# A change to a kernel

A Trainium2 kernel in raw Bass. Each change is traced through the code before it is run; then its result is given, and at the end why.

## The inputs

From the reference program:

~~~python
D_MODEL = 1024
BATCH = 1
SEQ = 512
DEPTH = 1
DEC_BATCH = 8
DEC_SEQ = 1
PAST_LEN = 4096
PAGE_SIZE = 128
ATT_GROUPS = ((128, 1), (512, 4), (2048, 16))
HEADS_PER_GROUP = 4
HEAD_DIM = 64
N_ATT_GROUPS = len(ATT_GROUPS)
N_ATT_HEADS = N_ATT_GROUPS * HEADS_PER_GROUP
ATT_OUT = HEADS_PER_GROUP * HEAD_DIM
QKV_GROUP = 3 * ATT_OUT
Q_BLOCK = 128
SSM_WIDTH = D_MODEL // 2
SSM_GROUP_CH = 16
SSM_GROUPS = SSM_WIDTH // SSM_GROUP_CH
SSM_STATE = 64
DT_MIN = 1e-3
DT_MAX = 1e-1
MEM_TOKENS = 256
MEM_HEADS = 4
MEM_HEAD_DIM = D_MODEL // 8
MEM_WIDTH = MEM_HEADS * MEM_HEAD_DIM
N_BRANCHES = 3
SSM_COL = N_ATT_GROUPS * QKV_GROUP
MEMQ_COL = SSM_COL + SSM_WIDTH
GATE_COL = MEMQ_COL + MEM_WIDTH
IN_COLS = GATE_COL + N_BRANCHES * D_MODEL
MOE_GROUPS = 4
EXPERTS_PER_GROUP = 8
N_EXPERTS = MOE_GROUPS * EXPERTS_PER_GROUP
TOP_K = 2
D_EXPERT = D_MODEL // 2
MOE_BLOCK = 128
RMS_EPS = 1e-6
kernel_name = 'hybrid_dilated_s5_hmoe_decode_step'
~~~

The reference program's inputs, by name, type and shape:

~~~text
x_prompt: float32 [1, 512, 1024]
x_sample: float32 [8, 1, 1024]
cache_swa0_k: float32 [1, 8, 128, 4, 64]
cache_swa0_v: float32 [1, 8, 128, 4, 64]
cache_swa1_k: float32 [1, 8, 512, 4, 64]
cache_swa1_v: float32 [1, 8, 512, 4, 64]
cache_swa2_k: float32 [1, 8, 2048, 4, 64]
cache_swa2_v: float32 [1, 8, 2048, 4, 64]
cache_mem_k: float32 [1, 8, 256, 4, 128]
cache_mem_v: float32 [1, 8, 256, 4, 128]
state_ssm_re: float32 [1, 8, 32, 64]
state_ssm_im: float32 [1, 8, 32, 64]
mem_prompt: float32 [1, 256, 1024]
norm1: float32 [1, 1024]
w_in: float32 [1, 1024, 6400]
lam_re: float32 [1, 32, 64]
lam_im: float32 [1, 32, 64]
log_dt: float32 [1, 32]
ssm_b_re: float32 [1, 32, 64, 16]
ssm_b_im: float32 [1, 32, 64, 16]
ssm_c_re: float32 [1, 32, 16, 64]
ssm_c_im: float32 [1, 32, 16, 64]
ssm_d: float32 [1, 512]
w_glu: float32 [1, 512, 512]
b_glu: float32 [1, 512]
w_att_out: float32 [1, 256, 1024]
w_ssm_out: float32 [1, 512, 1024]
w_mem_out: float32 [1, 512, 1024]
w_o: float32 [1, 1024, 1024]
norm_mem: float32 [1, 1024]
w_mk: float32 [1, 1024, 512]
w_mv: float32 [1, 1024, 512]
norm2: float32 [1, 1024]
w_grp: float32 [1, 1024, 4]
b_grp: float32 [1, 4]
w_exp: float32 [1, 1024, 32]
b_exp: float32 [1, 32]
w1: float32 [1, 32, 1024, 512]
w3: float32 [1, 32, 1024, 512]
w2: float32 [1, 32, 512, 1024]
norm_f: float32 [1024]
~~~

## The kernel

This version passes the check below. Parts that the changes do not touch are left out, as marked.

~~~python
from contextlib import ExitStack
import concourse.bass as bass
import numpy as np
from concourse import mybir
F32 = mybir.dt.float32
U32 = mybir.dt.uint32
I32 = mybir.dt.int32
ALU = mybir.AluOpType
ACT = mybir.ActivationFunctionType
AX = mybir.AxisListType.X
P = 128
D = 1024
KT = D // P
SEQ, NB = 512, 8
TOK = SEQ + NB
HALF = TOK // 2
NCLS = 4
WINDOWS = (128, 512, 2048)
DILS = (1, 4, 16)
NG, NH, DH = 3, 4, 64
ATT = NH * DH
SSMW, SG, SCH, SST = 512, 32, 16, 64
NJ = SG * SST // P
CH = 8
NCH = SEQ // CH
YC = NCH + NB
XC = YC + NB
LEVELS = 6
MEM, MH, MD = 256, 4, 128
NE, NGRP, EPG, FE = 32, 4, 8, 512
FT = FE // P
CAP = 64
MAXP = -(-TOK // CAP)
NT = 5
ROWS = (P, P, P, P, NB)
EPS = 1e-6
BIG = 1e30
ATT_SCALE = DH ** -0.5
MEM_SCALE = MD ** -0.5
TWO_PI = 2 * np.pi
ROUND = 1.5 * 2.0 ** 23
PI_A = 6.28125
PI_B = float(np.float32(np.floor((TWO_PI - PI_A) * 2 ** 22) / 2 ** 22))
PI_C = float(np.float32(TWO_PI - PI_A - PI_B))
T_QKV, T_MQ = 4, 22
N_PROJ, N_MEMT, N_GATE = 26, 8, 24
N_FIRST = N_PROJ + N_MEMT
KB = 256
XN = 13
PROJ = 30
RING = 83
S5 = 91
MK = 187
TOTAL_KB = 207
WBUF = (S5 + 48, S5)
CONSTS = (("ident", P), ("triu", P), ("ones", P), ("smask", CH), ("esel", NB), ("rev4", NGRP),
          ("rev32", NE), ("yrow", NE), ("slot", CAP), ("tokid", NT), ("valid", NT),
          ("passes", MAXP), ("decbias", NG * P), ("eps", 1))
NCONST = sum(n for _, n in CONSTS)
def slope(h):
    return float(2.0 ** (-8.0 * (h + 1) / (NG * NH)))
def wait_from(eng, s, n):
    if n > 0:
        eng.wait_ge(s, n)
def build(nc, t):
    with ExitStack() as ctx:
        arena = ctx.enter_context(nc.sbuf_tensor("arena", [P, TOTAL_KB * KB], F32))
        bank = ctx.enter_context(nc.psum_tensor("bank", [P, 8, 512], F32))
        gather_rows = ctx.enter_context(nc.sbuf_tensor("gather_rows", [CAP, NE], U32))
        gather_cur = ctx.enter_context(nc.sbuf_tensor("gather_cur", [CAP, 2], U32))
        y_rows = ctx.enter_context(nc.sbuf_tensor("y_rows", [P, 2, NT], U32))
        n_pass = ctx.enter_context(nc.sbuf_tensor("n_pass", [1, 1], I32))
        def sem(name):
            return ctx.enter_context(nc.semaphore(name))
        def view(lo, dims):
            n = int(np.prod(dims))
            assert lo + n <= TOTAL_KB * KB, (lo, dims)
            v = arena[:, lo:lo + n]
            if len(dims) > 1:
                names = "abcd"[:len(dims)]
                v = v.rearrange(f"p ({' '.join(names)}) -> p {' '.join(names)}",
                                **dict(zip(names, dims)))
            return v
        def at(kb, *dims):
            return view(int(round(kb * KB)), dims)
        top = [0]
        def keep(*dims):
            v = view(top[0], dims)
            top[0] += int(np.prod(dims))
            assert top[0] <= XN * KB
            return v
# ... lines 92 to 96 left out
        ident, ones, eps_ap = c["ident"], c["ones"], c["eps"]
# ... lines 98 to 151 left out
        pr = at(work + 3, 6 * P)
        prT = at(MK, 6 * P)
        pm = [at(work, MEM), at(work + 1, MEM)]
        pmT = [at(MK + 4, MEM), at(MK + 5, MEM)]
        slot_k = [at(PROJ + 40, NG, 2, P), at(PROJ + 47, NG, 2, P)]
        slot_mk = [at(PROJ + 43, MH, MEM), at(PROJ + 50, MH, MEM)]
# ... lines 158 to 169 left out
        w_att, w_ssm, w_mem = at(PROJ, 2, D), at(PROJ + 8, 4, D), at(PROJ + 24, 4, D)
        w_o = [at(XN, 4, D), at(MK, 4, D)]
        x_rows = at(PROJ + 40, NT, D)
        h_rows = at(PROJ, NT, D)
        hn_rows = at(PROJ + 20, NT, D)
        gain2 = at(MK + 16, D)
        gain_f = at(XN + 12, D)
        hnT = [at(XN, KT, P), at(XN + 4, KT, P)]
        rtop = [0]
        def rt(*dims):
            v = view((PROJ + 40) * KB + rtop[0], dims)
            rtop[0] += int(np.prod(dims))
            assert rtop[0] <= 12 * KB
            return v
# ... lines 184 to 188 left out
        mtok = [rt(NT, NE), rt(NT, NE)]
        chosen, count, over = rt(NT, NE), rt(NE), rt(MAXP)
        slotk = [rt(NT), rt(NT)]
        gatek = [rt(NT), rt(NT)]
        row0 = [rt(NT), rt(NT)]
        inpass = [rt(NT), rt(NT)]
        gate_now = [rt(NT), rt(NT)]
        row_now = [rt(NT), rt(NT)]
        hot = [rt(NT, CAP), rt(NT, CAP)]
        wb = [(at(b, KT, FE), at(b + 16, KT, FE), at(b + 32, FT, D)) for b in WBUF]
        xg = [at(MK, D), at(MK + 4, D)]
        xgT = [at(MK + 8, KT, CAP), at(MK + 10, KT, CAP)]
        hT = [at(MK + 12, FT, CAP), at(MK + 13, FT, CAP)]
        sg = [at(MK + 14, FT, CAP), at(MK + 15, FT, CAP)]
        y_sb = [at(XN, D), at(XN + 4, D)]
        yk = [[at(PROJ + 20 + 8 * b + 4 * k, D) for k in range(2)] for b in range(2)]
        fin = [at(PROJ + 52 + 4 * b, D) for b in range(2)]
        names = ("cst", "ssmp", "x", "mem", "win0", "win1", "small", "wglu", "dist0", "kdec0", "kdec1",
                 "vdec0", "vdec1", "wout", "wo", "xr", "gain2", "gainf", "dt", "lrdt", "trig", "sq", "ss",
                 "rms", "xn", "mn", "tile", "evac", "vchain", "achain", "cplx", "job", "jobfree", "toep",
                 "ucomb", "sprev", "states", "yadd", "z", "ssm", "krows", "kout", "krest", "out", "S", "T", "nmax",
                 "exp", "pn", "PT", "ptc", "O", "oc", "gevac", "mS", "mnmax", "mexp", "mpn", "mPT", "mptc",
                 "mO", "moc", "dprod", "dkdone", "dcopy", "drow", "dnmax", "dexp", "dpd", "dback", "dbackc",
                 "dvdone", "doc", "Pj", "Pfree", "merged", "wo_mm", "h", "hss", "hrms", "hn", "hnout", "ht",
                 "hnT", "lg", "gmax", "gexp", "chosen", "rank", "rtab", "npass", "hot", "idxmm", "idx", "xg0",
                 "xg1", "cur", "xt", "xc", "gu", "sg", "hT", "y", "yc", "yo0", "yo1", "w13_0", "w13_1", "w2_0",
                 "w2_1", "yk0", "yk1", "fsum", "fadd", "yrow", "fss", "frms", "fin", "fout0", "fout1")
        s = {n: sem("s_" + n) for n in names + ("held",)}
        block = ctx.enter_context(nc.Block())
        class Jobs:
            def __init__(self):
                self.n = 0
            def take_pe(self, pe):
                wait_from(pe, s["jobfree"], self.n - 3)
                self.n += 1
                return bank[:, 4 + (self.n - 1) % 4, :]
            def take_act(self, act):
                act.wait_ge(s["job"], self.n + 1)
                self.n += 1
                return bank[:, 4 + (self.n - 1) % 4, :]
        J_ST = NJ * 2 // 4
        J_K = SG // 4
        J_UC = 4 * CH // 4
        J_U = -(-SG // 6)
        J_X = 2 * 3
        J_Y = SG // 4
        J_YT = 4 * 2
        J_GLU = 4 * 2
        E_ST = J_ST
        E_K = E_ST + J_K
        E_UC = E_K + J_UC
        E_U = E_UC + J_U
        E_X = E_U + J_X
        E_Y = E_X + J_Y
        E_YT = E_Y + J_YT
        E_GLU = E_YT + J_GLU
        J_KV = NG * 2 * NCLS
        E_KV = E_GLU + J_KV
        E_KVD = E_KV + NG
        E_MEM = E_KVD + 4
        KV = [(g, kv, r) for g in range(NG) for kv in (0, 1) for r in range(NCLS)]
        @block.sync
        def _(sp):
            sp.dma_start(ssm_in, t["ssm_in"]).then_inc(s["ssmp"], 16)
            sp.dma_start(xn, t["xT"]).then_inc(s["x"], 16)
            sp.dma_start(cst, t["consts"]).then_inc(s["cst"], 16)
            with sp.Fori(0, (N_FIRST + N_GATE) // 2) as i2:
                for u in range(2):
                    sp.wait_ge(s["tile"], i2 * 2 + (u + 1))
                    sp.dma_start(ring[u], t["w_stream"][bass.ds(i2 * 2 + u, 1)].rearrange(
                        "o p k c -> (o p) k c")).then_inc(s[f"win{u}"], 16)
            sp.wait_ge(s["moc"], 4 * MH)
            for b in range(2):
# ... lines 262 to 280 left out
            sp.dma_start(w_o[0], t["w_o"][:, 0:4, :]).then_inc(s["wo"], 16)
            sp.wait_ge(s["krest"], 16 * (2 * NG + 2))
            sp.dma_start(w_o[1], t["w_o"][:, 4:8, :]).then_inc(s["wo"], 16)
            sp.wait_ge(s["dvdone"], NB)
            for T in range(4):
                sp.dma_start(x_rows[:, T, :], t["x_prompt"].rearrange("(a r) c -> r a c", r=NCLS)[T]
                             ).then_inc(s["xr"], 16)
            sp.dma_start(x_rows[0:NB, 4, :], t["x_sample"]).then_inc(s["xr"], 16)
            sp.dma_start(gain2, t["norm2"].partition_broadcast(P)).then_inc(s["gain2"], 16)
            sp.wait_ge(s["wo_mm"], NT)
            sp.dma_start(gain_f, t["norm_f"].partition_broadcast(P)).then_inc(s["gainf"], 16)
            for T in range(NT):
                sp.wait_ge(s["hn"], T + 1)
                sp.dma_start(t["hn_dram"][T * P:T * P + ROWS[T], :], hn_rows[0:ROWS[T], T, :]
                             ).then_inc(s["hnout"], 16)
            sp.wait_ge(s["npass"], 1)
            n_p = sp.value_load(n_pass[0:1, 0:1], min_val=1, max_val=MAXP)
            with sp.Fori(0, n_p) as p:
                with sp.Fori(0, NE // 2) as e2:
                    for u in range(2):
                        w1, w3, w2 = wb[u]
                        e = e2 * 2 + u
                        for w, name in ((w1, "w1"), (w3, "w3")):
                            if name == "w1":
                                sp.wait_ge(s["gu"], p * NE + e2 * 2 + (u + 1))
                            sp.dma_start(w, t[name][bass.ds(e, 1)].rearrange(
                                "o (k p) f -> p (o k) f", p=P)).then_inc(s[f"w13_{u}"], 16)
                        sp.wait_ge(s["y"], p * NE + e2 * 2 + (u + 1))
                        sp.dma_start(w2, t["w2"][bass.ds(e, 1)].rearrange(
                            "o (f p) d -> p (o f) d", p=P)).then_inc(s[f"w2_{u}"], 16)
            for T in range(NT):
                sp.wait_ge(s["fin"], T + 1)
                if T < 4:
                    sp.dma_start(t["y_prompt"].rearrange("(a r) c -> r a c", r=NCLS)[T], fin[T % 2]
                                 ).then_inc(s[f"fout{T % 2}"], 16)
                else:
                    sp.dma_start(t["y_sample"], fin[T % 2][0:NB, :]).then_inc(s[f"fout{T % 2}"], 16)
            sp.wait_ge(s["fout0"], 3 * 16)
            sp.wait_ge(s["fout1"], 2 * 16)
        @block.gpsimd
        def _(pool):
# ... lines 322 to 328 left out
            pool.wait_ge(s["tile"], 2 + 2)
            with pool.Fori(0, NB) as b:
                for g in range(NG):
                    n = (WINDOWS[g] - 1) * ATT
                    for kv in "kv":
                        src = t[f"cache_swa{g}_{kv}"][bass.ds(b, 1)].rearrange("o m c -> o (m c)")
                        dst = t[f"sample_swa{g}_{kv}"][bass.ds(b, 1)].rearrange("o m c -> o (m c)")
                        pool.dma_start(dst[:, 0:n].rearrange("o (q x) -> (o q) x", q=16),
                                       src[:, ATT:ATT + n].rearrange("o (q x) -> (o q) x", q=16)
# ... lines 338 to 342 left out
            for k in range(CH):
                lo = (k % NCLS) * P + k // NCLS
                pool.tensor_copy(ucomb[:, :, k, 0:NCH], proj[:, 0:4, lo:lo + P - 1:2]).then_inc(s["ucomb"], 1)
            pool.tensor_copy(ucomb[:, :, 0, NCH:YC], proj[:, 0:4, SEQ:TOK]).then_inc(s["ucomb"], 1)
            pool.tensor_copy(ucomb[:, :, CH - 1, YC:XC], proj[:, 0:4, SEQ:TOK]).then_inc(s["ucomb"], 1)
# ... lines 348 to 372 left out
            pool.wait_ge(s["npass"], 1)
            n_p = pool.value_load(n_pass[0:1, 0:1], min_val=1, max_val=MAXP)
            with pool.Fori(0, n_p) as p:
                pool.wait_ge(s["idx"], p + 1)
                pool.sem_inc(s["held"], 1)
                with pool.Fori(0, NE // 2) as e2:
                    for u in range(2):
                        pool.wait_ge(s["xt"], p * NE + e2 * 2 + (u + 1))
                        pool.tensor_copy(gather_cur[:, u:u + 1], gather_rows[:, bass.ds(e2 * 2 + u, 1)]
                                         ).then_inc(s["cur"], 1)
                        pool.wait_ge(s["cur"], p * NE + e2 * 2 + (u + 1))
                        pool.sem_inc(s["held"], 1)
                        pool.indirect_dma_start(
                            out=xg[u][0:CAP, :], out_offset=None, in_=t["hn_dram"],
                            in_offset=bass.IndirectOffsetOnAxis(ap=gather_cur[:, u:u + 1], axis=0)
                        ).then_inc(s[f"xg{u}"], 16)
                for u in range(2):
                    pool.wait_ge(s[f"yo{u}"], p * (16 * NE // 2) + (16 * NE // 2 + 16))
                pool.wait_ge(s["yrow"], p * 2 + 2)
                for T in range(NT):
                    pool.wait_ge(s["fsum"], p * NT + (NT + T - 1 if T >= 2 else NT))
                    pool.sem_inc(s["held"], 1)
                    for k in range(2):
                        pool.indirect_dma_start(
                            out=yk[T % 2][k][0:ROWS[T], :], out_offset=None, in_=t["y_dram"],
                            in_offset=bass.IndirectOffsetOnAxis(ap=y_rows[0:ROWS[T], k, T:T + 1], axis=0)
                        ).then_inc(s[f"yk{T % 2}"], 16)
            pool.wait_ge(s["kout"], 16 * (2 * NG))
            pool.wait_ge(s["krest"], 16 * (2 * NG + 2))
            pool.wait_ge(s["out"], 16 * (2 + 2 * NG * NB))
        @block.tensor
        def _(pe):
            pe.sem_inc(s["tile"], 2)
            pe.sem_inc(s["gu"], 2)
            pe.sem_inc(s["y"], 2)
            pe.sem_inc(s["xt"], 2)
            pe.wait_ge(s["cst"], 16)
            for k in range(KT):
                pe.wait_ge(s["sq"], k + 1)
                for h in range(2):
                    last = pe.matmul(bank[:, h, 0:HALF], ones, sq[:, k, h * HALF:(h + 1) * HALF],
                                     start=k == 0, stop=k == KT - 1)
            last.then_inc(s["ss"], 1)
            for k in range(KT):
                pe.wait_ge(s["sq"], KT + k + 1)
                last = pe.matmul(bank[:, 6, 0:MEM], ones, sqm[:, k, :], start=k == 0, stop=k == KT - 1)
            last.then_inc(s["ss"], 1)
            pe.wait_ge(s["xn"], KT)
            with pe.Fori(0, N_PROJ // 2) as i2:
                for u in range(2):
                    pe.wait_ge(s[f"win{u}"], i2 * 16 + 16)
# ... lines 424 to 430 left out
            pe.wait_ge(s["mn"], KT)
            with pe.Fori(0, N_MEMT // 2) as i2:
                for u in range(2):
                    pe.wait_ge(s[f"win{u}"], i2 * 16 + 16 * (N_PROJ // 2 + 1))
# ... lines 435 to 441 left out
            for ri in range(2):
                for j4 in range(NJ // 4):
                    b = jobs.take_pe(pe)
                    for q in range(4):
                        last = pe.transpose(b[:, q * P:(q + 1) * P], ba[:, ri, j4 * 4 + q], ident)
                    last.then_inc(s["job"], 1)
            pe.wait_ge(s["cplx"], 2)
# ... lines 449 to 530 left out
            def gate_tile(i):
                wait_from(pe, s["gevac"], i)
                n = N_FIRST + i
                pe.wait_ge(s[f"win{n % 2}"], 16 * (n // 2 + 1))
                for k in range(KT):
                    for h in range(2):
                        last = pe.matmul(bank[:, h, 0:HALF], ring[n % 2][:, k, :],
                                         xn[:, k, h * HALF:(h + 1) * HALF], start=k == 0, stop=k == KT - 1)
                last.then_inc(s["tile"], 1)
            def scores(it):
                r, h = divmod(it, NH)
                o, q = 64 * (h % 2), h // 2
                wait_from(pe, s["T"], it)
                for g in range(NG):
                    keys = proj[o:o + 64, T_QKV + 6 * g + 2 + q, 0:SEQ] if g == 0 else \
                        proj[o:o + 64, T_QKV + 6 * g + 2 + q, r * P:(r + 1) * P]
                    out = bank[:, 2, :] if g == 0 else bank[:, 3, (g - 1) * P:g * P]
                    last = pe.matmul(out, proj[o:o + 64, T_QKV + 6 * g + q, r * P:(r + 1) * P], keys,
                                     start=True, stop=True)
                last.then_inc(s["S"], 1)
# ... lines 551 to 572 left out
            def mem_scores(it):
                r, h = divmod(it, MH)
                wait_from(pe, s["mexp"], it - 1)
                pe.matmul(bank[:, 2 + it % 2, 0:MEM], proj[:, T_MQ + h, r * P:(r + 1) * P], mkv[:, h, :],
                          start=True, stop=True).then_inc(s["mS"], 1)
# ... lines 578 to 673 left out
            pe.wait_ge(s["wo"], 32)
            pe.wait_ge(s["merged"], KT)
            for T in range(NT):
                if T == 4:
                    pe.wait_ge(s["h"], 1)
                b0 = (2 * T + 6) % 8
                for half in range(2):
                    for k in range(KT):
                        last = pe.matmul(bank[0:ROWS[T], b0 + half, :], gates[:, 3 * k, T * P:T * P + ROWS[T]],
                                         w_o[k // 4][:, k % 4, half * 512:(half + 1) * 512],
                                         start=k == 0, stop=k == KT - 1)
                last.then_inc(s["wo_mm"], 1)
            pe.wait_ge(s["h"], NT)
            for T in range(NT):
# ... lines 688 to 690 left out
                for k in range(KT):
                    last = pe.transpose(bank[:, 2 * (T % 2) + k // 4, k % 4 * P:k % 4 * P + n],
                                        hn_rows[0:n, T, k * P:(k + 1) * P], ident[0:n, 0:n])
                last.then_inc(s["ht"], 1)
                pe.wait_ge(s["hnT"], T + 1)
# ... lines 696 to 708 left out
            pe.wait_ge(s["npass"], 1)
            n_p = pe.value_load(n_pass[0:1, 0:1], min_val=1, max_val=MAXP)
            with pe.Fori(0, n_p) as p:
                pe.wait_ge(s["hot"], p + 1)
                for k in range(2):
                    for T in range(NT):
                        last = pe.matmul(bank[0:CAP, 7, 0:NE], hot[k][:, T, :], mtok[k][:, T, :],
                                         start=k == 0 and T == 0, stop=k == 1 and T == NT - 1)
                last.then_inc(s["idxmm"], 1)
                pe.wait_ge(s["idx"], p + 1)
                pe.sem_inc(s["held"], 1)
                with pe.Fori(0, NE // 2) as e2:
                    for u in range(2):
                        w1, w3, w2 = wb[u]
                        step = p * NE + e2 * 2
                        loads = p * (NE // 2) + e2
                        pe.wait_ge(s[f"xg{u}"], loads * 16 + 16)
                        pe.wait_ge(s["xc"], step + (u + 1))
                        pe.sem_inc(s["held"], 1)
                        for k in range(KT):
                            last = pe.transpose(bank[:, u, k * CAP:(k + 1) * CAP], xg[u][0:CAP, k * P:(k + 1) * P],
                                                ident[0:CAP, 0:CAP])
                        last.then_inc(s["xt"], 1)
                        pe.wait_ge(s["xc"], step + (u + 3))
                        pe.wait_ge(s["hT"], step + (u + 1))
                        pe.wait_ge(s[f"w13_{u}"], loads * 32 + 32)
                        for i, w in enumerate((w1, w3)):
                            for f in range(FT):
                                for k in range(KT):
                                    lo = (i * FT + f) * CAP
                                    last = pe.matmul(bank[:, 2 + u, lo:lo + CAP], w[:, k, f * P:(f + 1) * P],
                                                     xgT[u][:, k, :], start=k == 0, stop=k == KT - 1)
                        last.then_inc(s["gu"], 1)
                        pe.wait_ge(s["hT"], step + (u + 3))
                        pe.wait_ge(s["yc"], step + (u + 1))
                        pe.wait_ge(s[f"w2_{u}"], loads * 16 + 16)
                        for half in range(2):
                            for f in range(FT):
                                last = pe.matmul(bank[0:CAP, 4 + 2 * u + half, :], hT[u][:, f, :],
                                                 w2[:, f, half * 512:(half + 1) * 512],
                                                 start=f == 0, stop=f == FT - 1)
                        last.then_inc(s["y"], 1)
                pe.wait_ge(s["yc"], p * NE + (NE + 2))
        @block.scalar
        def _(act):
            act.sem_inc(s["evac"], 2)
            act.sem_inc(s["yc"], 2)
            for u in range(2):
                act.sem_inc(s[f"yo{u}"], 16)
            act.wait_ge(s["ssmp"], 16)
            act.activation(par[:, 0], ssm_in[:, 2], ACT.Exp).then_inc(s["dt"], 1)
# ... lines 760 to 770 left out
            act.activation(rmsm, bank[:, 6, 0:MEM], ACT.Sqrt, bias=eps_ap, scale=1.0 / D).then_inc(s["rms"], 1)
            with act.Fori(0, N_PROJ // 2) as i2:
                for u in range(2):
                    act.wait_ge(s["tile"], i2 * 2 + (u + 3))
                    dst = proj[:, bass.ds(i2 * 2 + u, 1), :].rearrange("p o (h t) -> p (o h) t", h=2)
                    act.activation(dst, bank[:, 2 * u:2 * u + 2, 0:HALF], ACT.Copy).then_inc(s["evac"], 1)
            with act.Fori(0, N_MEMT // 2) as i2:
                for u in range(2):
                    act.wait_ge(s["tile"], i2 * 2 + (N_PROJ + u + 3))
                    act.activation(mkv[:, bass.ds(i2 * 2 + u, 1), :].rearrange("p o t -> p (o t)"),
                                   bank[:, 2 * u, 0:MEM], ACT.Copy).then_inc(s["evac"], 1)
            jobs = Jobs()
            for ri in range(2):
                for j4 in range(NJ // 4):
                    b = jobs.take_act(act)
                    act.activation(state_in[:, ri, j4 * 4:j4 * 4 + 4, :].rearrange("p a b -> p (a b)"), b, ACT.Copy
                                   ).then_inc(s["jobfree"], 1)
            for j4 in range(NJ // 4):
                for odd in range(2):
                    b = jobs.take_act(act)
                    act.activation(kern[:, odd, j4 * 4:j4 * 4 + 4, :].rearrange("p a b -> p (a b)"), b, ACT.Copy
                                   ).then_inc(s["jobfree"], 1)
            for ct in range(4):
# ... lines 794 to 842 left out
            for g, kv, r in KV:
# ... lines 844 to 846 left out
                dst = k_rows[g % 2][:, r, :] if kv == 0 else v_rows[:, g, r, :]
                act.activation(dst, b[:, 0:ATT], ACT.Copy).then_inc(s["jobfree"], 1)
                if r == NCLS - 1:
                    act.wait_ge(s["jobfree"], jobs.n)
# ... lines 851 to 857 left out
            for kv in (1, 0):
                for m in range(2):
                    b = jobs.take_act(act)
                    act.activation((mv_rows if kv else mk_rows)[:, m, :], b, ACT.Copy).then_inc(s["jobfree"], 1)
                act.wait_ge(s["jobfree"], jobs.n)
                act.sem_inc(s["krows"], 1)
            def gate_out(i):
                act.wait_ge(s["tile"], 2 + N_FIRST + i + 1)
                act.activation(gates[:, i, :].rearrange("p (h t) -> p h t", h=2), bank[:, 0:2, 0:HALF], ACT.Exp,
                               scale=-1.0).then_inc(s["gevac"], 1)
            act.wait_ge(s["kout"], 16 * (2 * NG))
            for it in range(NCLS * NH):
# ... lines 870 to 876 left out
                act.activation(prT[:, 0:512], bank[:, 4, :], ACT.Copy)
                act.activation(prT[:, 512:768], bank[:, 5, 0:256], ACT.Copy).then_inc(s["ptc"], 1)
            for it in range(NCLS * MH):
                act.wait_ge(s["mnmax"], it + 1)
# ... lines 881 to 889 left out
                wait_from(act, s["mO"], it - 1)
                act.activation(pmT[it % 2], bank[:, 4 + it % 2, 0:MEM], ACT.Copy).then_inc(s["mptc"], 1)
            act.wait_ge(s["dnmax"], 2)
            act.activation(dsc[0:64].rearrange("p a b -> p (a b)"), dsc[0:64].rearrange("p a b -> p (a b)"),
# ... lines 894 to 897 left out
            act.wait_ge(s["dback"], 1)
            act.activation(dpT.rearrange("p a b -> p (a b)"), bank[:, 4, 0:NG * 64], ACT.Copy).then_inc(s["dbackc"], 1)
            act.activation(dmT.rearrange("p a b -> p (a b)"), bank[:, 5, 0:64], ACT.Copy).then_inc(s["dbackc"], 1)
            act.activation(dpn[0:NB].rearrange("p a b -> p (a b)"), bank[0:NB, 7, 0:NG * 64], ACT.Copy
                           ).then_inc(s["dbackc"], 1)
            for T in range(NT):
# ... lines 904 to 912 left out
            for T in range(NT):
# ... lines 914 to 918 left out
                act.activation(hnT[T % 2][:, 0:4, 0:n],
                               bank[:, 2 * (T % 2), :].rearrange("p (k a) -> p k a", k=4)[:, :, 0:n], ACT.Copy)
                act.activation(hnT[T % 2][:, 4:8, 0:n],
                               bank[:, 2 * (T % 2) + 1, :].rearrange("p (k a) -> p k a", k=4)[:, :, 0:n],
                               ACT.Copy).then_inc(s["hnT"], 1)
            act.wait_ge(s["gmax"], 1)
            act.activation(ex4.rearrange("p a b -> p (a b)"), ex4.rearrange("p a b -> p (a b)"), ACT.Exp
                           ).then_inc(s["gexp"], 1)
            act.wait_ge(s["gmax"], 2)
            act.activation(r5[5], r5[4], ACT.Exp).then_inc(s["gexp"], 1)
            act.wait_ge(s["npass"], 1)
            act.wait_ge(s["lg"], NT)
            n_p = act.value_load(n_pass[0:1, 0:1], min_val=1, max_val=MAXP)
            with act.Fori(0, n_p) as p:
                with act.Fori(0, NE // 2) as e2:
                    for u in range(2):
                        step = p * NE + e2 * 2
                        act.wait_ge(s["gu"], step + (u + 3))
                        act.wait_ge(s["hT"], step + (u + 1))
                        act.activation(sg[u].rearrange("p a b -> p (a b)"), bank[:, 2 + u, 0:FT * CAP], ACT.Silu
                                       ).then_inc(s["sg"], 1)
                        act.wait_ge(s["y"], step + (u + 3))
                        act.wait_ge(s[f"yo{u}"], (p * (NE // 2) + e2) * 16 + 16)
                        for half in range(2):
                            last = act.activation(y_sb[u][0:CAP, half * 512:(half + 1) * 512],
                                                  bank[0:CAP, 4 + 2 * u + half, :], ACT.Copy)
                        last.then_inc(s["yc"], 1)
                        act.wait_ge(s["yc"], step + (u + 3))
                        act.wait_ge(s["fsum"], p * NT + NT)
                        act.dma_start(t["y_slots"][bass.ds(e2 * 2 + u, 1)].rearrange("a c d -> (a c) d"),
                                      y_sb[u][0:CAP, :]).then_inc(s[f"yo{u}"], 16)
            for T in range(NT):
                n = ROWS[T]
                act.wait_ge(s["fsum"], n_p * NT + (T + 1))
                if T >= 2:
                    act.wait_ge(s[f"fout{T % 2}"], 16 * (T // 2))
                act.activation(fin[T % 2][0:n, :], h_rows[0:n, T, :], ACT.Square,
                               accum_out=stat[0:n, 42 + T:43 + T]).then_inc(s["fss"], 1)
                act.wait_ge(s["fss"], T + 1)
                act.activation(stat[0:n, 47 + T:48 + T], stat[0:n, 42 + T:43 + T], ACT.Sqrt, bias=eps_ap[0:n],
                               scale=1.0 / D).then_inc(s["frms"], 1)
        @block.vector
        def _(dve):
            TT, TS, STT = dve.tensor_tensor, dve.tensor_scalar, dve.scalar_tensor_tensor
            chain = [0]
            def then(*ins):
                for i in ins:
                    i.then_inc(s["vchain"], 1)
                chain[0] += len(ins)
                dve.wait_ge(s["vchain"], chain[0])
            dve.sem_inc(s["xc"], 2)
            dve.sem_inc(s["hT"], 2)
            dve.sem_inc(s["fsum"], NT)
            lr, li, dt = ssm_in[:, 0], ssm_in[:, 1], par[:, 0]
            lrdt, mag, ang, red, s1, sh = (par[:, i] for i in range(1, 7))
            dve.wait_ge(s["ssmp"], 16)
            dve.wait_ge(s["dt"], 1)
            TT(lrdt, lr, dt, ALU.mult).then_inc(s["lrdt"], 1)
            then(TT(ang, li, dt, ALU.mult))
            kk = par[:, 7]
            then(TS(kk, ang, 1.0 / TWO_PI, ROUND, ALU.mult, ALU.add))
# ... lines 980 to 1029 left out
            def ri(x, *idx):
                return [x[(slice(None), i) + idx] for i in range(2)]
            def wide(x, axis, shape):
                return x.unsqueeze(axis).to_broadcast([P] + list(shape))
# ... lines 1034 to 1097 left out
            def o_copy(it):
                r, h = divmod(it, NH)
                o = 64 * (h % 2)
                dve.wait_ge(s["O"], it + 1)
                dve.tensor_copy(attT[o:o + 64, h // 2, r * P:(r + 1) * P], bank[o:o + 64, 6, 0:P]
                                ).then_inc(s["oc"], 1)
# ... lines 1104 to 1124 left out
            def mo_copy(it):
                r, h = divmod(it, MH)
                dve.wait_ge(s["mO"], it + 1)
                dve.tensor_copy(memT[:, h, r * P:(r + 1) * P], bank[:, 6 + it % 2, 0:P]).then_inc(s["moc"], 1)
# ... lines 1129 to 1146 left out
            for half in range(2):
                dve.tensor_copy(ds_k[:, :, half * 32:half * 32 + 16],
                                bank[:, 1 + half, 0:NG * 64].rearrange("p (g r) -> p g r", g=NG)
                                [:, :, half * 32:half * 32 + 16]).then_inc(s["dcopy"], 1)
            dve.tensor_copy(ds_m.rearrange("p a b -> p (a b)"), bank[:, 3, 0:64]).then_inc(s["dcopy"], 1)
            dve.wait_ge(s["drow"], 1)
# ... lines 1153 to 1168 left out
            for g in range(NG):
                TS(dpd[0:64, g, :], ident[0:64, 0:64], dsc[0:64, g, P:P + 1], None, ALU.mult).then_inc(s["dpd"], 1)
            dve.wait_ge(s["dvdone"], NB)
            dve.tensor_copy(attT[:, :, SEQ:TOK], bank[:, 6, 0:16].rearrange("p (q b) -> p q b", q=2)
# ... lines 1173 to 1175 left out
            for j in range(KT):
# ... lines 1177 to 1184 left out
                then(TT(gates[:, 3 * j, :], gates[:, 3 * j, :], gates[:, 3 * j + 1, :], ALU.add))
                TT(gates[:, 3 * j, :], gates[:, 3 * j, :], gates[:, 3 * j + 2, :], ALU.add).then_inc(s["merged"], 1)
            dve.wait_ge(s["xr"], 16 * NT)
            for T in range(NT):
# ... lines 1189 to 1209 left out
            def over5(x, n):
                return x.unsqueeze(1).to_broadcast([P, NT, n])
            def first_max(out, x, mx, key, rev, n, kbest):
                then(dve.tensor_reduce(mx, x, AX, ALU.max))
                then(TT(key, x, wide(mx, 2, (NT, n)), ALU.is_equal))
                then(TT(key, key, over5(rev, n), ALU.mult))
                then(dve.tensor_reduce(kbest, key, AX, ALU.max))
                then(TT(out, over5(rev, n), wide(kbest, 2, (NT, n)), ALU.is_equal))
# ... lines 1218 to 1251 left out
            dve.wait_ge(s["npass"], 1)
            n_p = dve.value_load(n_pass[0:1, 0:1], min_val=1, max_val=MAXP)
            with dve.Fori(0, n_p) as p:
                for k in range(2):
                    TT(hot[k], over5(c["slot"], CAP), wide(slotk[k], 2, (NT, CAP)), ALU.is_equal
                       ).then_inc(s["rtab"], 1)
                dve.wait_ge(s["rtab"], p * 12 + 2)
                dve.sem_inc(s["hot"], 1)
                for k in range(2):
                    dve.tensor_reduce(inpass[k], hot[k], AX, ALU.add).then_inc(s["rtab"], 1)
                    TT(row_now[k], row0[k], slotk[k], ALU.add).then_inc(s["rtab"], 1)
                dve.wait_ge(s["rtab"], p * 12 + 6)
                for k in range(2):
                    TT(row_now[k], row_now[k], inpass[k], ALU.mult).then_inc(s["rtab"], 1)
                    TT(gate_now[k], gatek[k], inpass[k], ALU.mult).then_inc(s["rtab"], 1)
                    TS(slotk[k], slotk[k], -float(CAP), None, ALU.add).then_inc(s["rtab"], 1)
                dve.wait_ge(s["rtab"], p * 12 + 12)
                for k in range(2):
                    dve.tensor_copy(y_rows[:, k, :], row_now[k]).then_inc(s["yrow"], 1)
                dve.wait_ge(s["idxmm"], p + 1)
                dve.tensor_copy(gather_rows[:, :], bank[0:CAP, 7, 0:NE]).then_inc(s["idx"], 1)
                with dve.Fori(0, NE // 2) as e2:
                    for u in range(2):
                        step = p * NE + e2 * 2
                        dve.wait_ge(s["xt"], step + (u + 3))
                        dve.wait_ge(s["gu"], step + (u + 1))
                        dve.tensor_copy(xgT[u].rearrange("p a b -> p (a b)"), bank[:, u, :]).then_inc(s["xc"], 1)
                        dve.wait_ge(s["sg"], step + (u + 1))
                        dve.wait_ge(s["y"], step + (u + 1))
                        TT(hT[u].rearrange("p a b -> p (a b)"), sg[u].rearrange("p a b -> p (a b)"),
                           bank[:, 2 + u, FT * CAP:2 * FT * CAP], ALU.mult).then_inc(s["hT"], 1)
                for T in range(NT):
                    n = ROWS[T]
                    per = 96 if T % 2 == 0 else 64
                    dve.wait_ge(s[f"yk{T % 2}"], p * per + 32 * (T // 2 + 1))
                    STT(out=h_rows[0:n, T, :], in0=yk[T % 2][0][0:n, :], scalar=gate_now[0][0:n, T:T + 1],
                        in1=h_rows[0:n, T, :], op0=ALU.mult, op1=ALU.add).then_inc(s["fadd"], 1)
                    dve.wait_ge(s["fadd"], p * NT + (T + 1))
                    STT(out=h_rows[0:n, T, :], in0=yk[T % 2][1][0:n, :], scalar=gate_now[1][0:n, T:T + 1],
                        in1=h_rows[0:n, T, :], op0=ALU.mult, op1=ALU.add).then_inc(s["fsum"], 1)
# ... lines 1292 to 1298 left out
def shape_constants():
    c = {}
    i = np.arange(P)
    c["ident"] = np.eye(P)
    c["triu"] = (i[:, None] < i[None, :])
    c["ones"] = np.ones((P, P))
# ... lines 1305 to 1310 left out
    c["rev4"] = np.tile(NGRP - np.arange(NGRP), (P, 1))
    c["rev32"] = np.tile(NE - np.arange(NE), (P, 1))
    c["yrow"] = np.tile(np.arange(NE) * CAP, (P, 1))
    c["slot"] = np.tile(np.arange(CAP), (P, 1))
    c["tokid"] = i[:, None] + P * np.arange(NT)[None, :]
    c["valid"] = c["tokid"] < TOK
    c["passes"] = np.tile(CAP * np.arange(MAXP), (P, 1))
# ... lines 1318 to 1337 left out
def kernel(**inputs):
# ... lines 1339 to 1342 left out
    def feat(w):
        return w.reshape(-1, P, w.shape[-1]).transpose(1, 0, 2)
    def states(x):
        lead = x.shape[:-2]
        y = x.reshape(lead + (NJ, P))
        return np.moveaxis(y, -1, 0)
# ... lines 1349 to 1391 left out
    for name, x in a.items():
        x = np.ascontiguousarray(x)
        arrays["in_" + name] = x
        t[name] = nc.dram_tensor("in_" + name, x.shape, F32, kind="ExternalInput").ap()
    for name, shape in outs.items():
        t[name] = nc.dram_tensor("out_" + name, shape, F32, kind="ExternalOutput").ap()
    t["hn_dram"] = nc.dram_tensor("hn_dram", (TOK, D), F32).ap()
    t["y_dram"] = nc.dram_tensor("y_dram", (NE * CAP, D), F32).ap()
# ... lines 1400 to 1403 left out
    def swa(kind, g, kv):
        x = o[f"{kind}_swa{g}_{kv}"]
        return x.reshape(1, 1 if kind == "prompt" else NB, -1, NH, DH)
    def st_p(i):
        return np.ascontiguousarray(o["st_prompt"][:, i].T).reshape(1, 1, SG, SST)
    def st_d(i):
        return np.ascontiguousarray(o["st_dec"][:, i].transpose(2, 1, 0)).reshape(1, NB, SG, SST)
# ... lines 1411 to 1417 left out
~~~

## The check

Each version is built for the chip and then run in the instruction-level simulator with its race detector on. The run must end, and the outputs must be finite and agree with the reference within bounds. A version can fail by a data race, a semaphore race, a deadlock, NaN or inf, wrong values, a read of memory that it has not written, or a refusal by the build. The simulator fills memory that was never written with NaN and refuses most reads of bytes that still belong to an earlier tile.

## Change 1, to the kernel above

~~~diff
--- before.py
+++ after.py
@@ -195,12 +195,13 @@
         gate_now = [rt(NT), rt(NT)]
         row_now = [rt(NT), rt(NT)]
         hot = [rt(NT, CAP), rt(NT, CAP)]
-        wb = [(at(b, KT, FE), at(b + 16, KT, FE), at(b + 32, FT, D)) for b in WBUF]
+        wb = [(at(b, 2, KT, FE), at(b + 32, 2, 2, D)) for b in WBUF]
         xg = [at(MK, D), at(MK + 4, D)]
         xgT = [at(MK + 8, KT, CAP), at(MK + 10, KT, CAP)]
-        hT = [at(MK + 12, FT, CAP), at(MK + 13, FT, CAP)]
-        sg = [at(MK + 14, FT, CAP), at(MK + 15, FT, CAP)]
-        y_sb = [at(XN, D), at(XN + 4, D)]
+        hT = [at(MK + 12, 2, P), at(MK + 13, 2, P)]
+        sg = [at(MK + 14, FE // 2), at(MK + 15, FE // 2)]
+        hidden = [at(MK + 16, FE // 2), at(MK + 17, FE // 2)]
+        y_sb = [at(XN, D // 2), at(XN + 2, D // 2)]
         yk = [[at(PROJ + 20 + 8 * b + 4 * k, D) for k in range(2)] for b in range(2)]
         fin = [at(PROJ + 52 + 4 * b, D) for b in range(2)]
         names = ("cst", "ssmp", "x", "mem", "win0", "win1", "small", "wglu", "dist0", "kdec0", "kdec1",
@@ -211,7 +212,7 @@
                  "mO", "moc", "dprod", "dkdone", "dcopy", "drow", "dnmax", "dexp", "dpd", "dback", "dbackc",
                  "dvdone", "doc", "Pj", "Pfree", "merged", "wo_mm", "h", "hss", "hrms", "hn", "hnout", "ht",
                  "hnT", "lg", "gmax", "gexp", "chosen", "rank", "rtab", "npass", "hot", "idxmm", "idx", "xg0",
-                 "xg1", "cur", "xt", "xc", "gu", "sg", "hT", "y", "yc", "yo0", "yo1", "w13_0", "w13_1", "w2_0",
+                 "xg1", "cur", "xt", "xc", "gu", "sg", "hid", "ht2", "hT", "y", "yc", "yo0", "yo1", "w13_0", "w13_1", "w2_0",
                  "w2_1", "yk0", "yk1", "fsum", "fadd", "yrow", "fss", "frms", "fin", "fout0", "fout1")
         s = {n: sem("s_" + n) for n in names + ("held",)}
         block = ctx.enter_context(nc.Block())
@@ -249,6 +250,15 @@
         KV = [(g, kv, r) for g in range(NG) for kv in (0, 1) for r in range(NCLS)]
         @block.sync
         def _(sp):
+            def load_expert(u, e, n):
+                w13, w2 = wb[u]
+                sp.wait_ge(s["gu"], n * 2 + 2)
+                for i, name in enumerate(("w1", "w3")):
+                    sp.dma_start(w13[:, i], t[name][bass.ds(e, 1)].rearrange(
+                        "o (p k) f -> p (o k) f", p=P)).then_inc(s[f"w13_{u}"], 16)
+                sp.wait_ge(s["y"], n * 2 + 2)
+                sp.dma_start(w2, t["w2"][bass.ds(e, 1)].rearrange(
+                    "o (q p j) d -> p (o q) j d", q=2, p=P)).then_inc(s[f"w2_{u}"], 16)
             sp.dma_start(ssm_in, t["ssm_in"]).then_inc(s["ssmp"], 16)
             sp.dma_start(xn, t["xT"]).then_inc(s["x"], 16)
             sp.dma_start(cst, t["consts"]).then_inc(s["cst"], 16)
@@ -287,27 +297,25 @@
                              ).then_inc(s["xr"], 16)
             sp.dma_start(x_rows[0:NB, 4, :], t["x_sample"]).then_inc(s["xr"], 16)
             sp.dma_start(gain2, t["norm2"].partition_broadcast(P)).then_inc(s["gain2"], 16)
+            sp.wait_ge(s["merged"], KT)
+            load_expert(0, 0, 0)
             sp.wait_ge(s["wo_mm"], NT)
+            load_expert(1, 1, 1)
             sp.dma_start(gain_f, t["norm_f"].partition_broadcast(P)).then_inc(s["gainf"], 16)
             for T in range(NT):
                 sp.wait_ge(s["hn"], T + 1)
                 sp.dma_start(t["hn_dram"][T * P:T * P + ROWS[T], :], hn_rows[0:ROWS[T], T, :]
                              ).then_inc(s["hnout"], 16)
+            with sp.Fori(0, NE // 2 - 1) as e2:
+                for u in range(2):
+                    load_expert(u, e2 * 2 + (u + 2), e2 * 2 + (u + 2))
             sp.wait_ge(s["npass"], 1)
             n_p = sp.value_load(n_pass[0:1, 0:1], min_val=1, max_val=MAXP)
-            with sp.Fori(0, n_p) as p:
-                with sp.Fori(0, NE // 2) as e2:
-                    for u in range(2):
-                        w1, w3, w2 = wb[u]
-                        e = e2 * 2 + u
-                        for w, name in ((w1, "w1"), (w3, "w3")):
-                            if name == "w1":
-                                sp.wait_ge(s["gu"], p * NE + e2 * 2 + (u + 1))
-                            sp.dma_start(w, t[name][bass.ds(e, 1)].rearrange(
-                                "o (k p) f -> p (o k) f", p=P)).then_inc(s[f"w13_{u}"], 16)
-                        sp.wait_ge(s["y"], p * NE + e2 * 2 + (u + 1))
-                        sp.dma_start(w2, t["w2"][bass.ds(e, 1)].rearrange(
-                            "o (f p) d -> p (o f) d", p=P)).then_inc(s[f"w2_{u}"], 16)
+            with sp.If(n_p > 1):
+                with sp.Fori(1, n_p) as p:
+                    with sp.Fori(0, NE // 2) as e2:
+                        for u in range(2):
+                            load_expert(u, e2 * 2 + u, p * NE + e2 * 2 + u)
             for T in range(NT):
                 sp.wait_ge(s["fin"], T + 1)
                 if T < 4:
@@ -403,9 +411,10 @@
         @block.tensor
         def _(pe):
             pe.sem_inc(s["tile"], 2)
-            pe.sem_inc(s["gu"], 2)
-            pe.sem_inc(s["y"], 2)
+            pe.sem_inc(s["gu"], 4)
+            pe.sem_inc(s["y"], 4)
             pe.sem_inc(s["xt"], 2)
+            pe.sem_inc(s["ht2"], 2)
             pe.wait_ge(s["cst"], 16)
             for k in range(KT):
                 pe.wait_ge(s["sq"], k + 1)
@@ -719,35 +728,42 @@
                 pe.sem_inc(s["held"], 1)
                 with pe.Fori(0, NE // 2) as e2:
                     for u in range(2):
-                        w1, w3, w2 = wb[u]
+                        w13, w2 = wb[u]
                         step = p * NE + e2 * 2
                         loads = p * (NE // 2) + e2
                         pe.wait_ge(s[f"xg{u}"], loads * 16 + 16)
                         pe.wait_ge(s["xc"], step + (u + 1))
                         pe.sem_inc(s["held"], 1)
                         for k in range(KT):
-                            last = pe.transpose(bank[:, u, k * CAP:(k + 1) * CAP], xg[u][0:CAP, k * P:(k + 1) * P],
+                            last = pe.transpose(bank[:, u, k * CAP:(k + 1) * CAP], xg[u][0:CAP, k:D:KT],
                                                 ident[0:CAP, 0:CAP])
                         last.then_inc(s["xt"], 1)
                         pe.wait_ge(s["xc"], step + (u + 3))
+                        pe.wait_ge(s["hid"], step + (u + 1))
+                        pe.wait_ge(s[f"w13_{u}"], loads * 32 + 32)
+                        for k in range(KT):
+                            for q in range(2):
+                                last = pe.matmul(bank[64 * q:64 * q + CAP, 2 + u, :].rearrange("p (i f) -> p i f", i=2),
+                                                 xgT[u][:, k, :], w13[:, :, k, q * FE // 2:(q + 1) * FE // 2],
+                                                 start=k == 0, stop=k == KT - 1)
+                                if k == KT - 1:
+                                    last.then_inc(s["gu"], 1)
                         pe.wait_ge(s["hT"], step + (u + 1))
-                        pe.wait_ge(s[f"w13_{u}"], loads * 32 + 32)
-                        for i, w in enumerate((w1, w3)):
-                            for f in range(FT):
-                                for k in range(KT):
-                                    lo = (i * FT + f) * CAP
-                                    last = pe.matmul(bank[:, 2 + u, lo:lo + CAP], w[:, k, f * P:(f + 1) * P],
-                                                     xgT[u][:, k, :], start=k == 0, stop=k == KT - 1)
-                        last.then_inc(s["gu"], 1)
+                        pe.wait_ge(s["hid"], step + (u + 3))
+                        for j in range(2):
+                            last = pe.transpose(bank[:, 4 + u, j * P:(j + 1) * P], hidden[u][:, j:FE // 2:2], ident)
+                        last.then_inc(s["ht2"], 1)
                         pe.wait_ge(s["hT"], step + (u + 3))
                         pe.wait_ge(s["yc"], step + (u + 1))
                         pe.wait_ge(s[f"w2_{u}"], loads * 16 + 16)
-                        for half in range(2):
-                            for f in range(FT):
-                                last = pe.matmul(bank[0:CAP, 4 + 2 * u + half, :], hT[u][:, f, :],
-                                                 w2[:, f, half * 512:(half + 1) * 512],
+                        for f in range(FT):
+                            for q in range(2):
+                                last = pe.matmul(bank[64 * q:64 * q + CAP, 6 + u, :],
+                                                 hT[u][:, f % 2, f // 2 * CAP:(f // 2 + 1) * CAP],
+                                                 w2[:, f // 2, f % 2, q * 512:(q + 1) * 512],
                                                  start=f == 0, stop=f == FT - 1)
-                        last.then_inc(s["y"], 1)
+                                if f == FT - 1:
+                                    last.then_inc(s["y"], 1)
                 pe.wait_ge(s["yc"], p * NE + (NE + 2))
         @block.scalar
         def _(act):
@@ -933,20 +949,16 @@
                 with act.Fori(0, NE // 2) as e2:
                     for u in range(2):
                         step = p * NE + e2 * 2
-                        act.wait_ge(s["gu"], step + (u + 3))
-                        act.wait_ge(s["hT"], step + (u + 1))
-                        act.activation(sg[u].rearrange("p a b -> p (a b)"), bank[:, 2 + u, 0:FT * CAP], ACT.Silu
-                                       ).then_inc(s["sg"], 1)
-                        act.wait_ge(s["y"], step + (u + 3))
+                        act.wait_ge(s["gu"], p * (2 * NE) + e2 * 4 + (2 * u + 6))
+                        act.wait_ge(s["hid"], step + (u + 1))
+                        act.activation(sg[u], bank[:, 2 + u, 0:FE // 2], ACT.Silu).then_inc(s["sg"], 1)
+                        act.wait_ge(s["y"], p * (2 * NE) + e2 * 4 + (2 * u + 6))
                         act.wait_ge(s[f"yo{u}"], (p * (NE // 2) + e2) * 16 + 16)
-                        for half in range(2):
-                            last = act.activation(y_sb[u][0:CAP, half * 512:(half + 1) * 512],
-                                                  bank[0:CAP, 4 + 2 * u + half, :], ACT.Copy)
-                        last.then_inc(s["yc"], 1)
+                        act.activation(y_sb[u], bank[:, 6 + u, :], ACT.Copy).then_inc(s["yc"], 1)
                         act.wait_ge(s["yc"], step + (u + 3))
                         act.wait_ge(s["fsum"], p * NT + NT)
-                        act.dma_start(t["y_slots"][bass.ds(e2 * 2 + u, 1)].rearrange("a c d -> (a c) d"),
-                                      y_sb[u][0:CAP, :]).then_inc(s[f"yo{u}"], 16)
+                        act.dma_start(t["y_slots"][bass.ds(e2 * 2 + u, 1)].rearrange(
+                            "a c (q d) -> (a q) c d", q=2), y_sb[u]).then_inc(s[f"yo{u}"], 16)
             for T in range(NT):
                 n = ROWS[T]
                 act.wait_ge(s["fsum"], n_p * NT + (T + 1))
@@ -967,6 +979,7 @@
                 chain[0] += len(ins)
                 dve.wait_ge(s["vchain"], chain[0])
             dve.sem_inc(s["xc"], 2)
+            dve.sem_inc(s["hid"], 2)
             dve.sem_inc(s["hT"], 2)
             dve.sem_inc(s["fsum"], NT)
             lr, li, dt = ssm_in[:, 0], ssm_in[:, 1], par[:, 0]
@@ -1274,12 +1287,15 @@
                     for u in range(2):
                         step = p * NE + e2 * 2
                         dve.wait_ge(s["xt"], step + (u + 3))
-                        dve.wait_ge(s["gu"], step + (u + 1))
+                        dve.wait_ge(s["gu"], p * (2 * NE) + e2 * 4 + (2 * u + 2))
                         dve.tensor_copy(xgT[u].rearrange("p a b -> p (a b)"), bank[:, u, :]).then_inc(s["xc"], 1)
                         dve.wait_ge(s["sg"], step + (u + 1))
-                        dve.wait_ge(s["y"], step + (u + 1))
-                        TT(hT[u].rearrange("p a b -> p (a b)"), sg[u].rearrange("p a b -> p (a b)"),
-                           bank[:, 2 + u, FT * CAP:2 * FT * CAP], ALU.mult).then_inc(s["hT"], 1)
+                        dve.wait_ge(s["ht2"], step + (u + 1))
+                        TT(hidden[u], sg[u], bank[:, 2 + u, FE // 2:FE], ALU.mult).then_inc(s["hid"], 1)
+                        dve.wait_ge(s["ht2"], step + (u + 3))
+                        dve.wait_ge(s["y"], p * (2 * NE) + e2 * 4 + (2 * u + 2))
+                        dve.tensor_copy(hT[u].rearrange("p a b -> p (a b)"), bank[:, 4 + u, 0:2 * P]
+                                        ).then_inc(s["hT"], 1)
                 for T in range(NT):
                     n = ROWS[T]
                     per = 96 if T % 2 == 0 else 64
~~~

### Trace

1. Hunks in order.
 - Views: `wb` becomes (w13 [P,2,8,512], w2 [P,2,2,1024]). `hT`, `sg` and `y_sb` are reshaped, and `hidden` is new at MK+16 and MK+17.
 - Names: `hid` and `ht2` are added.
 - SP: `load_expert` is new. Experts 0 and 1 load early after `merged` and `wo_mm`, the rest of pass 0 before `npass`, and later passes under `sp.If(n_p > 1)`.
 - PE: initial `gu` and `y` become 4, `ht2` 2. Strided transposes, up matmuls on two partition halves of bank 2+u, transposes into bank 4+u, and down matmuls on two halves of bank 6+u.
 - ACT: Silu over 256 columns, one copy to `y_sb`, and a reshaped store.
 - DVE: initial `hid` 2, product into `hidden`, then a copy to `hT`.

2. Space in KB. wb[0] starts at 139: w13 is 8192 floats (32 KB) to 171, and w2 is 4096 floats to 187. wb[1] is 91 to 139. `hT` is 256 floats at 199 and 200, `sg` at 201 and 202, `hidden` at 203 and 204, inside the 207 limit. `y_sb` is 13-15 and 15-17. All are disjoint from `xg` (187-195) and `xgT` (195-199). `hidden` overlays `gain2` (203-207), whose consumer is the hn stage. DVE reaches the expert loop only through `xt`, hence the gather and `npass`, well after hn. `y_sb` overlays `hnT`, and ACT holds `act.wait_ge(s["lg"], NT)` before the loop.

3. Is the feature order consistent? Load "o (p k) f -> p (o k) f" puts weight row 8p+k at [p,k]. The transpose takes `xg[u][0:CAP, k:D:KT]`, columns k, k+8, ..., 128 of them, so output partition p is feature 8p+k. These agree for k=0, 3, 7. Eight blocks of 64 columns fill the 512 of bank u.

4. Up matmul: out `bank[64q:64q+64, 2+u]` is viewed [64,2,256]; rhs is w13[:, :, k, 256q:256q+256], shape [128,2,256]; N is 512, one bank. Row 64q+c then holds w1 columns 256q.. in 0:256 and w3 columns in 256:512. Silu and product give `hidden[64q+c, f]` for feature 256q+f.

5. Do the interleaved groups spoil each other's accumulation? For q=0 and q=1 both have `start=k == 0` in one bank. The Trainium skill's PSUM page says first_mm clears the bank only over the 32-partition quadrants written; q=0 writes quadrants 0 and 1, q=1 writes 2 and 3. So the groups are independent. The output start of 64 is a legal column tile.

6. Second transpose: `hidden[u][:, j:FE // 2:2]` is 128 columns, giving [p, 64q+c] of feature 256q+2p+j. w2 loads "(q p j)", row 256q+2p+j at [p,q,j]. The down matmul for f=3 uses hT[:,1,64:128] and w2[:,1,1,...], both q'=1 and j=1; f=0 uses 0 and 0. They match. Output halves land on partitions 64q+c, columns 512q.., and `y_sb` keeps that order. Again the two groups in a bank own separate quadrants.

7. Store: destination "a c (q d) -> (a q) c d" has shape [2,64,512]; source is [128,512]. Traversal order is q, c, d on both sides, so each element goes to its place. Would the build refuse unequal shapes? Element counts are equal, 65536. The Trainium skill's DMA page chooses the engine count from both patterns' slowest dims separately (2 and 128 gives 2), and the completion still totals 16. That supports different splits, though the builder's own check is not shown; a small doubt stays.

8. Can a size-1 `o` or `a` be grouped with a dim whose stride does not chain? For w1, k has stride FE and size 8, not reaching o's stride. The printed pool copy groups `"o (q x) -> (o q) x"` over `dst[:, 0:n]` with n=(W-1)*ATT, and that does not chain to the row pitch either. The same kind of grouping is thus already accepted.

9. Semaphore counts, with n = 32p+2e2+u. After m experts `gu` and `y` are 4+2m; `hid`, `ht2`, `hT`, `xc`, `yc` are 2+m.
 - SP load n waits 2n+2, i.e. m=n-1, experts through n-2 done: n=0 waits 2, n=1 waits 4 (both given at start), n=2 waits 6 (expert 0 done), n=31 waits 64, n=32 waits 66 (expert 30).
 - ACT waits p*64+4e2+2u+6 = 2n+6: expert n, both halves. DVE waits 2n+2: n-2.
 - All these waits sit on even values, so a first-half increment never suffices. MATMULs complete in order per the TensorE page, and every increment comes from PE.

10. Buffer reuse.
 - Bank 2+u: PE waits `hid` n+1, so DVE's product of n-2 finished, which itself followed `sg`.
 - `sg`: ACT waits `hid` n+1.
 - `hidden`: DVE waits `ht2` n+1, then PE reads after `hid` n+3.
 - Bank 4+u: PE waits `hT` n+1; DVE reads after `ht2` n+3.
 - hT: DVE waits `y` 2n+2; PE waits `hT` n+3.
 - Bank 6+u: PE waits `yc` n+1; ACT reads after `y` 2n+6.
 - xgT: `gu` 2n+2.
 - y_sb: the `yo` wait is retained, and the store follows `yc` n+3.
 
 Bank 7 also takes the index matmul; `pe.wait_ge(s["yc"], p * NE + (NE + 2))` ends each pass, and PE waits `idx` before the experts. No bank is shared by two engines unordered.

11. Cycle? Expert 0: gather, xt, xc, w13, gu, Silu, hid, transpose, ht2, hT copy, w2, y, yc. Each waits only for something earlier or for n-2. SP now enters pass 0 before `npass`, after issuing all `hnout` stores, so routing is not starved by printed lines. Trip e2=14 loads 30 and 31; pass 1 starts at e=0, n=32. With n_p=1 the `If` skips. Every pass has its loads counted: 32 per expert on `w13_u`, 16 on `w2_u`. A second load of a slot is issued only after the first was waited on and used, so counts do not mix.

12. Early loads: do they overwrite live bytes? Expert 0 writes 139-187 after `merged` reaches 8, expert 1 writes 91-139 after `wo_mm`. The output matmul reads `gates[:, 3 * k]`, up to tile 21, and `w_o` at 13-29 and 187-203. The definition of `gates` is left out; its 24 tiles of 520 floats take 48.75 KB, and the split of the two waits suits a start near 91, where tile 21 ends at 135.7. Printed h, hn and rt storage is 30-82, outside the loads. Other tenants of 91-187 are in left-out lines, so this cannot be fully closed.

13. Operand checks: the DVE product has one PSUM input; ACT and DVE read PSUM in fp32; all 128 partitions of banks 2+u and 6+u are written by the two halves before being read. `hidden` is written whole before its transposes.

14. Weighing: no printed fault remains. The riskiest new access is the early expert-0 load, closed as far as shown by `sp.wait_ge(s["merged"], KT)`; after it come the reshaped store and `sp.If`. A pass is forecast, with an unseen overlap or a build refusal as the residual.

Verdict before the run: it passes the check (chance of passing: 83 in 100).

### Result

The version passed the check.

## Why change 1 passed

A near version deadlocked:

~~~text
DeadlockException: Deadlock detected!
simulate(): machine quiescent with 14 timeline(s) still parked — deadlock:
  The program has branches, so an instruction said to be still to come may never run.
  Core 0: SP is stuck at I-5078 (FusedRegOps, just before kernel.py:257): s_gu (Sem199) is 68 and must be >= 70. Everything found on this core that adds to it has run; PE I-3005 (Matmult, kernel.py:745) is the last in program order.
  Core 0: ACT is stuck at I-3789 (Activation, kernel.py:966): s_f
~~~

From that version to this one:

~~~diff
--- before.py
+++ after.py
@@ -312,8 +312,9 @@
             sp.wait_ge(s["npass"], 1)
             n_p = sp.value_load(n_pass[0:1, 0:1], min_val=1, max_val=MAXP)
-            with sp.Fori(1, n_p) as p:
-                with sp.Fori(0, NE // 2) as e2:
-                    for u in range(2):
-                        load_expert(u, e2 * 2 + u, p * NE + e2 * 2 + u)
+            with sp.If(n_p > 1):
+                with sp.Fori(1, n_p) as p:
+                    with sp.Fori(0, NE // 2) as e2:
+                        for u in range(2):
+                            load_expert(u, e2 * 2 + u, p * NE + e2 * 2 + u)
             for T in range(NT):
                 sp.wait_ge(s["fin"], T + 1)
~~~

The easiest place to break is the SP loop for later passes when the router needs only one. It starts at 1, so with `n_p` equal to 1 its range is empty. `with sp.If(n_p > 1):` then keeps SP out, and it goes on to `sp.wait_ge(s["fin"], T + 1)`.

The near version lacks only that line, and SP parks on `s_gu`, 68 against 70. PE gives 4 at the start and 2 per expert, so 68 means 32 experts: exactly one pass. `load_expert` waits for `n * 2 + 2`, so 70 is n = 34. Loads 32 (66) and 33 (68) went through, and they belong to p = 1, a pass that did not exist. The body of `Fori(1, n_p)` was therefore entered on an empty range. That rule comes from the message with this arithmetic.

SP then never stored `fin`. ACT's parked wait is cut off at `s_f`; likely it is the `fout` wait before `Square` that those stores raise.

The kernel before the change was protected by `Fori(0, n_p)` with `min_val=1`, always at least one trip. A run with two or more passes is not printed, so that path is not shown as run.

On a chip. No chip run of this version is shown, and a pass in the simulator leaves that open.

The trace in hindsight. The forecast was right. Step 9's counts decide the ordering: 2n+2 against 4+2m gives m = n-1, and 64, 66 for n = 31, 32 recompute. Step 11 states that with n_p=1 "the `If` skips", which is the line that matters, but it does not ask what an unguarded empty loop would do, and the last step names `sp.If` only after other risks. Step 7 left the builder's view of the store open, while step 8 took the grouped loads as accepted from the printed pool copy; the pass settles that the builder accepts both. Step 12 rested on the left-out start of `gates`; the pass settles that no race or wrong value arose from the early loads in that run.

To carry over. When a first trip is peeled off a runtime loop, so that it starts at 1 instead of 0, check the smallest trip count: here an unguarded `Fori(1, n_p)` ran its body with `n_p` equal to 1, and a guard was needed.
